# A change to a kernel

A Trainium2 kernel in raw Bass. Each change is traced through the code before it is run; then its result is given, and at the end why.

## The inputs

From the reference program:

~~~python
D_MODEL = 1024
BATCH = 1
SEQ = 256
DEPTH = 2
POOL_WINDOWS = (2, 4, 8, 16)
POOL_GROUP = D_MODEL // 8
POOL_WIDTH = POOL_GROUP * len(POOL_WINDOWS)
SSM_D_INNER = D_MODEL
SSM_HEAD_DIM = 64
SSM_HEADS = SSM_D_INNER // SSM_HEAD_DIM
SSM_GROUPS = 2
SSM_STATE = 128
SSM_CONV = 4
SSM_CHUNK = 128
SSM_CONV_DIM = SSM_D_INNER + 2 * SSM_GROUPS * SSM_STATE
EVEN_IN = POOL_WIDTH + SSM_D_INNER + SSM_CONV_DIM + SSM_HEADS
EVEN_MIX = POOL_WIDTH + SSM_D_INNER
FOX_HEADS = 8
FOX_HEAD_DIM = 64
FOX_WIDTH = FOX_HEADS * FOX_HEAD_DIM
MLA_HEADS = 8
MLA_NOPE = 64
MLA_ROPE = 32
MLA_V = 64
MLA_Q_RANK = 512
MLA_KV_RANK = 256
ROPE_THETA = 10000.0
ODD_IN = 3 * FOX_WIDTH + FOX_HEADS + MLA_Q_RANK + MLA_KV_RANK + MLA_ROPE
ODD_MIX = FOX_WIDTH + MLA_HEADS * MLA_V
ATTN_BLOCK = 128
D_FF = -(-8 * D_MODEL // (3 * 256)) * 256
DEEPNORM_ALPHA = (2 * DEPTH) ** 0.25
DEEPNORM_BETA = (8 * DEPTH) ** -0.25
N_EVEN = (DEPTH + 1) // 2
N_ODD = DEPTH // 2
LN_EPS = 1e-5
RMS_EPS = 1e-6
def setup_inputs(seed=0):
    out = dict(first_inputs(seed))
    for name, value in second_inputs(seed + 1).items():
        if name != "x":
            out[name + "_2"] = value
    return out
def setup_inputs(seed=0):
    import zlib
    import numpy as np
    out = dict(_drawn_inputs(seed))
    spreads = {}
    factors = {'pool_scale': 3.017,
     'conv_b': 8.0,
     'q_norm_w': 8.0,
     'kv_norm_w': 7.732,
     'norm_gains_2': 4.045}
    for name, (base, spread) in spreads.items():
        noise = np.random.default_rng([zlib.crc32(name.encode()), seed]).standard_normal(out[name].shape)
        drawn = base * np.exp(spread * noise) if base else spread * noise
        out[name] = jnp.asarray(drawn.astype(out[name].dtype))
    for name, factor in factors.items():
        out[name] = (out[name] * factor).astype(out[name].dtype)
    return out
~~~

## The kernel

This version passes the check below. Parts that the changes do not touch are left out, as marked.

~~~python
from contextlib import ExitStack
import numpy as np
import concourse.bass as bass
from concourse import mybir
F32 = mybir.dt.float32
F32R = mybir.dt.float32r
ALU = mybir.AluOpType
ACT = mybir.ActivationFunctionType
AX = mybir.AxisListType
P = 128
S = 256
D = 1024
KT = D // P
CH = 2048
RING = 3
HEADS = 16
FOX_H = 8
MLA_H = 8
D_FF = 2816
D_FF2 = 4096
ALPHA = (2 * 2) ** 0.25
LN_EPS = 1e-5
RMS_EPS = 1e-6
NEG = -1e30
CONST_COLS = {}
# ... lines 26 to 30 left out
CONST_W = _at
ROPE_ROW = 64
def shape_constants():
    c = np.zeros((P, CONST_W), np.float32)
    def put(name, a):
        o, w = CONST_COLS[name]
        c[:a.shape[0], o:o + w] = a
# ... lines 38 to 56 left out
    put("inv_count", np.tile(np.concatenate([1 / np.minimum(t + 1, w) for w in (2, 4, 8, 16)])[None], (P, 1)).astype(np.float32))
    return c
def build(nc, A, out, stop=None):
    ctx = ExitStack()
    with ctx:
        def sb(name, shape, dt=F32, stack=ctx):
            return stack.enter_context(nc.sbuf_tensor(name, shape, dt))
        sems = {}
        def sem(name):
            if name not in sems:
                sems[name] = ctx.enter_context(nc.semaphore(name))
            return sems[name]
# ... lines 69 to 115 left out
        lmat = sq[:, :, :].rearrange("p k (a s) -> p (k a) s", a=2)
        rows = [sb(f"vec_rows{i}", [P, P]) for i in range(3)]
        pool_w_sb = sb("pool_w_sb", [P, 4, P])
        with ExitStack() as odd:
            qz = sb("qz", [P, FOX_H, S], F32, odd)
            kf = sb("kf", [P, 4, S], F32, odd)
            v_tok = sb("v_tok", [P, 2, 512], F32, odd)
            neg_f = sb("neg_f", [P, S], F32, odd)
            cq = sb("cq", [P, 4, S], F32, odd)
            cq_hi = sb("cq_hi", [P, 4, S], F32R, odd)
            cq_lo = sb("cq_lo", [P, 4, S], F32R, odd)
            ckv = sb("ckv", [P, 2, S], F32, odd)
            ckv_hi = sb("ckv_hi", [P, 2, S], F32R, odd)
            ckv_lo = sb("ckv_lo", [P, 2, S], F32R, odd)
            qm = sb("qm", [96, MLA_H, S], F32, odd)
            km = sb("km", [96, MLA_H, S], F32, odd)
            kr = sb("kr", [96, 2, S], F32, odd)
            vm_tok = sb("vm_tok", [P, 2, 512], F32, odd)
            row_max = sb("row_max", [P, 2, 2], F32, odd)
            row_sum = sb("row_sum", [P, 2, 2], F32, odd)
        kr_cos, kr_rot = x_dec[:, 768:1024], kr[:, 1, :]
        hid_flat = hid[:, :, :, :].rearrange("p a b s -> p (a b s)")
        prob = hid_flat[:, 0:768].rearrange("p (a n) -> p a n", a=2)
        prob_t = hid_flat[:, 768:1536].rearrange("p (a n) -> p a n", a=2)
        sc_sb = x_dec[:, 0:768].rearrange("p (a n) -> p a n", a=2)
        with ExitStack() as conv2:
            ada_raw = sb("ada_raw", [P, 2, CH], F32, conv2)
            ada_acc = sb("ada_acc", [P, 3, CH], F32, conv2)
            c_sb = sb("c_sb", [P, 2, 2, S], F32, conv2)
            b_sb = sb("b_sb", [P, 2, 2, S], F32, conv2)
            cv = sb("cv", [P, 2, 2, 1 + S + 1], F32, conv2)
            cv_acc = sb("cv_acc", [P, 2, 2, S], F32, conv2)
        def cst(name, rows_=P):
            o, w = CONST_COLS[name]
            return const[0:rows_, o:o + w]
        ident, triu = cst("ident"), cst("triu")
        def vec(t, c):
            return vecs[:, t, c:c + 1]
        PS = ctx.enter_context(nc.psum_tensor("PS", [P, 8, 512], F32))
        ACC = [PS[:, n // 2, (n % 2) * S:(n % 2) * S + S] for n in range(8)]
        def bank2(b):
            return PS[:, b, :].rearrange("p (a s) -> p a s", a=2)
        chunks = []
        first = {}
        def col_chunk(w, k, c0, n, copies=1):
            chunks.append((w[0:k * P, c0:c0 + n].rearrange("(k p) n -> p k n", p=P), k, n, copies))
        def row_chunk(w, r0):
            chunks.append((w[r0:r0 + 2 * P, :].rearrange("(k p) n -> p k n", p=P), 2, D, 1))
        E_IN, O_IN = A["even_w_in"][0], A["odd_w_in"][0]
        XBC0, DT0 = 512 + 1024, 512 + 1024 + 1536
        first["even"] = len(chunks)
        col_chunk(E_IN, 8, DT0, 16, 8)
        for c in (XBC0 + 1024, XBC0 + 1280, XBC0, XBC0 + 256, XBC0 + 512, XBC0 + 768, 0, 256, 512, 768, 1024, 1280):
            col_chunk(E_IN, 8, c, 256)
        first["even_out"] = len(chunks)
        for q in range(6):
            row_chunk(A["even_w_out"][0], 2 * P * q)
        def ffn_chunks(name, gate, up, down, n):
            first[name] = len(chunks)
            col_chunk(gate, 8, 0, 256)
            col_chunk(up, 8, 0, 256)
            for i in range(1, n):
                col_chunk(gate, 8, 256 * i, 256)
                col_chunk(up, 8, 256 * i, 256)
                row_chunk(down, 256 * (i - 1))
            row_chunk(down, 256 * (n - 1))
        NF = D_FF // 256
        ffn_chunks("ffn0", A["ffn_w_gate"][0], A["ffn_w_up"][0], A["ffn_w_down"][0], NF)
        first["odd"] = len(chunks)
        col_chunk(O_IN, 8, 1536, 8, 16)
        for c in (512, 768, 0, 256, 1024, 1280, 1544, 1800, 2056):
            col_chunk(O_IN, 8, c, 256)
        col_chunk(O_IN, 8, 2312, 32, 3)
        chunks.append((A["w_uq"][0][:, 0:384].rearrange("(k p) n -> p k n", p=P), 4, 384, 1))
        chunks.append((A["w_uq"][0][:, 384:768].rearrange("(k p) n -> p k n", p=P), 4, 384, 1))
        chunks.append((A["w_ukv"][0].rearrange("(k p) n -> p k n", p=P), 2, 1024, 1))
        first["odd_out"] = len(chunks)
        for q in range(4):
            row_chunk(A["odd_w_out"][0], 2 * P * q)
        ffn_chunks("ffn1", A["ffn_w_gate"][1], A["ffn_w_up"][1], A["ffn_w_down"][1], NF)
        first["sc"] = len(chunks)
        SC_IN = A["sc_w_in_2"][0]
        for q in range(4):
            for part in (1, 2, 0):
                col_chunk(SC_IN, 8, part * D + 256 * q, 256)
            if q:
                row_chunk(A["sc_w_out_2"][0], 256 * (q - 1))
        row_chunk(A["sc_w_out_2"][0], 768)
        first["mlp"] = len(chunks)
        NM = D_FF2 // 256
        col_chunk(A["mlp_w_in_2"][0], 8, 0, 256)
        for i in range(1, NM):
            col_chunk(A["mlp_w_in_2"][0], 8, 256 * i, 256)
            row_chunk(A["mlp_w_out_2"][0], 256 * (i - 1))
        row_chunk(A["mlp_w_out_2"][0], 256 * (NM - 1))
        first["end"] = len(chunks)
        order = ["even", "ffn0", "odd", "ffn1", "sc", "mlp", "end"]
        n_chunks = first[order[order.index(stop) + 1]] if stop else len(chunks)
        last_stage = order.index(stop) if stop else len(order) - 1
        def on(stage):
            return order.index(stage) <= last_stage
        def slot(t, c):
            _, k, n, copies = chunks[c]
            n *= 1 if t is raw else copies
            return t[:, c % RING, 0:k * n].rearrange("p (k n) -> p k n", k=k)
        def split_view(t, c):
            _, k, n, copies = chunks[c]
            if copies == 1:
                return slot(t, c)
            if t is raw:
                return slot(t, c).rearrange("p k (o n) -> p k o n", o=1).to_broadcast([P, k, copies, n])
            return slot(t, c).rearrange("p k (o n) -> p k o n", o=copies)
        raw_landed = [sem(f"raw_landed{i}") for i in range(RING)]
        hi_split, lo_split, chunk_used = sem("hi_split"), sem("lo_split"), sem("chunk_used")
        NORM_TILES = {"ssm": 8, "ln0": 8, "ln1": 8, "qn": 4, "kvn": 2, "ln2": 8, "ln3": 8, "pre": 8, "post": 8,
                      "preff": 8, "postff": 8}
        def norm_incs(name, kind):
            pairs = NORM_TILES[name] // 2
            if kind in ("resid", "scaled_r"):
                return 4 if name in LNS else 0
            if kind == "folded":
                return 0 if name in ("qn", "kvn") else 5 if name in LNS else 3
            if kind == "small":
                return 4 if name in LNS else 0
            if kind in ("hi", "full", "lo"):
                return 0 if name in ("ln3", "post", "postff") else 2 * pairs if kind == "hi" else pairs
            return pairs if kind in ("sq", "scaled") else 1
        def norm(name, kind, n):
            before = 0
            for other in NORM_TILES:
                if other == name:
                    return sem(f"norm_{kind}"), before + n
                before += norm_incs(other, kind)
        NORM_BANKS = {"qn": (7, 7), "kvn": (7, 7), "ln2": (1, 2)}
        LNS = {"ln0": (60, 76), "ln1": (92, 108), "ln2": (68, 84), "ln3": (100, 116)}
        EVEN_STEPS = [("proj", p) for p in range(2, 7)] + [
            ("small", 0), ("proj", 7), ("head", 0), ("proj", 8), ("bcast", 0), ("proj", 9), ("state", 0), ("proj", 10),
            ("y", 0), ("proj", 11), ("head", 1), ("bcast", 1), ("pool", 0), ("proj", 12), ("pool", 1), ("y", 1)]
        ODD_STEPS = [("proj", p) for p in range(2, 7)] + [
            ("proj", 7), ("att", 0), ("proj", 8), ("att", 1), ("proj", 9), ("qn_sum", 0), ("att", 2), ("qn_out", 0),
            ("proj", 10), ("att", 3), ("kvn_sum", 0), ("att", 4), ("kvn_out", 0), ("uq", 0), ("att", 5), ("uq", 1),
            ("att", 6)] + [("mla", i) for i in range(5)] + [("att", 7)] + [
            ("mla", i) for i in range(5, 11)] + [("att", 8), ("att", 9), ("rows", 0), ("att", 10), ("rows", 1), ("att", 11),
            ("rows", 2), ("att", 12), ("att", 13), ("rows", 3), ("att", 14), ("rows", 4), ("att", 15), ("att", 16),
            ("rows", 5), ("att", 17)]
        MLA_ORDER = ["kr", "q0", "k0", "k1", "q1", "k2", "k3", "q2", "v0", "q3", "v1"]
        MLA_FILLS = [f for f in range(11, 26) if f not in (12, 14, 25)]
        def wait_fill_read(eng, f):
            kind = MLA_ORDER[f - 15] if f >= 15 else ""
            if kind == "kr":
                eng.wait_ge(sem("kr_sum"), 1)
            elif kind.startswith("q"):
                eng.wait_ge(sem("qm_rot"), int(kind[1]) + 1)
            else:
                eng.wait_ge(sem("odd_evac"), f + 1 - len([m for m in MLA_ORDER[:max(f - 15, 0)] if m == "kr" or m[0] == "q"]))
        def wait_fill(eng, f):
            if f in MLA_FILLS:
                eng.wait_ge(sem("mla_fill"), MLA_FILLS.index(f) + 1)
            else:
                eng.wait_ge(chunk_used, first["odd"] + {12: 12, 14: 13, 25: 14}.get(f, f + 1))
        ACC_ENDS = ["even_out", "ffn0", "odd_out", "ffn1", "sc", "mlp"]
        def wait_acc(eng, which, q):
            if q < 3:
                eng.wait_ge(sem("acc_done"), 3 * ACC_ENDS.index(which) + q + 1)
            else:
                order_ = ["even", "even_out", "ffn0", "odd", "odd_out", "ffn1", "sc", "mlp", "end"]
                eng.wait_ge(chunk_used, first[order_[order_.index(which) + 1]])
        ADA_N = 3 * KT
        def ada_step(dve, n):
            b, k = n // KT, n % KT
            dve.wait_ge(sem(f"ada_landed{n % 2}"), 16 * (n // 2 + 1))
            if k:
                dve.wait_ge(sem("ada_fma"), n)
                dve.scalar_tensor_tensor(out=ada_acc[:, b, :], in0=ada_raw[:, n % 2, :], scalar=silu_c[:, k:k + 1],
                                         in1=ada_acc[:, b, :], op0=ALU.mult, op1=ALU.add).then_inc(sem("ada_fma"), 1)
            else:
                dve.tensor_scalar(ada_acc[:, b, :], ada_raw[:, n % 2, :], silu_c[:, k:k + 1], None, ALU.mult)\
                    .then_inc(sem("ada_fma"), 1)
        def conv_silu(act, p):
            t = 8 + 2 * (p - 1) if p <= 2 else 2 * (p - 3)
            act.wait_ge(sem("conv_done"), p)
            act.activation(xbc[:, t:t + 2, :], conv_acc[:, p % 2, :, :], ACT.Silu).then_inc(sem("xbc_ready"), 1)
        v1, v2, v3 = rows
        vector_rows = (
            (v1, 0, 48, A["conv_w"][0].rearrange("j (t p) -> (j t) p", p=P)),
            (v1, 48, 12, A["conv_b"][0].rearrange("(t p) -> t p", p=P)),
            (v1, 60, 16, A["ln_mix_g"].rearrange("l (t p) -> (l t) p", p=P)),
            (v1, 76, 16, A["ln_mix_b"].rearrange("l (t p) -> (l t) p", p=P)),
            (v1, 92, 16, A["ln_ffn_g"].rearrange("l (t p) -> (l t) p", p=P)),
            (v1, 108, 16, A["ln_ffn_b"].rearrange("l (t p) -> (l t) p", p=P)),
            (v2, 0, 4, A["pool_scale"][0].rearrange("(t p) -> t p", p=P)),
            (v2, 4, 8, A["ssm_norm_w"][0].rearrange("(t p) -> t p", p=P)),
            (v2, 12, 4, A["q_norm_w"][0].rearrange("(t p) -> t p", p=P)),
            (v2, 16, 2, A["kv_norm_w"][0].rearrange("(t p) -> t p", p=P)),
            (v2, 18, 32, A["norm_gains_2"][0].rearrange("i (t p) -> (i t) p", p=P)),
            (v2, 50, 24, A["sc_conv_2"][0].rearrange("j (t p) -> (j t) p", p=P)),
            (v3, 0, 48, A["ada_b_2"][0].rearrange("(t p) -> t p", p=P)),
            (v3, 48, 8, A["c_2"][0].rearrange("(t p) -> t p", p=P)))
        block = ctx.enter_context(nc.Block())
        @block.sync
        def _(sp):
            for t in range(2):
                sp.dma_start(sq[:, 4 * t:4 * t + 4, :].rearrange("p a s -> p (a s)"),
                             A["x"][0, t * P:(t + 1) * P, :]).then_inc(sem("x_landed"), 16)
            for c in range(n_chunks):
                if c >= RING:
                    sp.wait_ge(lo_split, c - RING + 1)
                sp.dma_start(slot(raw, c), chunks[c][0]).then_inc(raw_landed[c % RING], 16)
            if stop:
                return
            for half in range(2):
                for t in range(2):
                    sp.wait_ge(sem(("out_rows_act", "out_rows_dve")[t]), half + 1)
                    sp.dma_start(out[0, t * P:(t + 1) * P, half * 512:half * 512 + 512],
                                 sq[:, 4 * t + 2 * half:4 * t + 2 * half + 2, :].rearrange("p a s -> p (a s)"))\
                      .then_inc(sem("stored"), 16)
            sp.wait_ge(sem("stored"), 64)
        @block.gpsimd
        def _(pool):
            for dst, o, n, src in vector_rows[6:]:
                pool.dma_start(dst[o:o + n, :], src).then_inc(sem("rows_landed_pool"), 16)
            pool.memset(ones[:, :], 1.0).then_inc(sem("fixed"), 1)
            with nc.allow_non_contiguous_dma(reason="a few small vectors"):
                for i, (name, n) in enumerate((("dt_bias", 16), ("a_log", 16), ("fgate_b", 8))):
                    pool.dma_start(head_vec[0:n, (0, 1, 3)[i]:(0, 1, 3)[i] + 1],
                                   A[name].rearrange("a (h o) -> (a h) o", o=1)).then_inc(sem("heads_landed"), 16)
                for e in range(2):
                    pool.dma_start(d_skip[64 * e:64 * e + 64, :],
                                   A["d_skip"][0:1, e::2].to_broadcast([64, KT])).then_inc(sem("heads_landed"), 16)
            pool.dma_start(pool_w_sb[:, :, :], A["pool_w"][0].rearrange("g c d -> c g d")).then_inc(sem("poolw_landed"), 16)
            for t in (u_pad[:, :, 0:16], win_a[:, :, 0:16], win_b[:, :, 0:16]):
                pool.memset(t, 0.0).then_inc(sem("pad_zero"), 1)
            pool.wait_ge(sem("pad_zero"), 3)
            pool.wait_ge(sem("even_evac"), 8)
            src = u_pad
            for lv, dst in enumerate((win_a, win_b, win_a, win_b)):
                sh = 1 << lv
                pool.tensor_tensor(dst[:, lv:4, 16:16 + S], src[:, lv:4, 16:16 + S], src[:, lv:4, 16 - sh:16 - sh + S],
                                   ALU.add).then_inc(sem("window"), 1)
                pool.wait_ge(sem("window"), lv + 1)
                src = dst
            for g, w in enumerate((2, 4, 8, 16)):
                t = (win_a, win_b)[g % 2]
                if g == 0:
                    pool.wait_ge(sem("const_landed"), 16)
                o = CONST_COLS["inv_count"][0] + 16 * g
                pool.tensor_tensor(t[:, g, 16:32], t[:, g, 16:32], const[:, o:o + 16], ALU.mult).then_inc(sem("window"), 1)
                pool.tensor_scalar(t[:, g, 32:16 + S], t[:, g, 32:16 + S], 1.0 / w, None, ALU.mult).then_inc(sem("window"), 1)
                pool.wait_ge(sem("window"), 4 + 2 * g + 2)
                pool.tensor_tensor(pool_y[:, g, :], t[:, g, 16:16 + S], u_pad[:, g, 16:16 + S], ALU.subtract)\
                    .then_inc(sem("pool_diff"), 1)
            if on("odd"):
                rr = slice(ROPE_ROW, 96)
                cos = cst("cos", 96)[rr, :]
                pool.wait_ge(sem("odd_evac"), 11)
                pool.tensor_tensor(kr_cos[rr, :], kr[rr, 0, :], cos, ALU.mult).then_inc(sem("kr_cos"), 1)
                pool.wait_ge(*norm("kvn", "var", 1))
                for q in range(4):
                    pool.wait_ge(sem("odd_evac"), 12 + q)
                    pool.tensor_tensor(sq[rr, 2 * q:2 * q + 2, :], qm[rr, 2 * q:2 * q + 2, :],
                                       cos.rearrange("p (o s) -> p o s", o=1).to_broadcast([32, 2, S]), ALU.mult)\
                        .then_inc(sem("qm_cos"), 1)
                pool.wait_ge(sem("kr_sum"), 1)
                pool.tensor_copy(km[rr, :, :], kr_rot[rr, :].rearrange("p (o s) -> p o s", o=1)
                                 .to_broadcast([32, MLA_H, S])).then_inc(sem("kr_rot"), 1)
            if on("ffn1"):
                pool.wait_ge(*norm("ln2", "lo", 4))
                for n in range(ADA_N):
                    if n >= 2:
                        pool.wait_ge(sem("ada_fma"), n - 1)
                    pool.dma_start(ada_raw[:, n % 2, :], A["ada_w_2"][0][n % KT * P:(n % KT + 1) * P,
                                                                         n // KT * CH:(n // KT + 1) * CH])\
                        .then_inc(sem(f"ada_landed{n % 2}"), 16)
        @block.tensor
        def _(pe):
            def mm3(dst, c, cols, k, hi, lo, start, stop_, kk=None):
                kk = k if kk is None else kk
                wh, wl = slot(w_hi, c)[:, kk, cols], slot(w_lo, c)[:, kk, cols]
                pe.matmul(dst, wh, hi, start=start, stop=False, skip_group_check=True)
                pe.matmul(dst, wh, lo, start=False, stop=False, skip_group_check=True)
                return pe.matmul(dst, wl, hi, start=False, stop=stop_, skip_group_check=True)
# ... lines 397 to 420 left out
            def rows_acc(c, hi, lo, k_first, k_last, b0=0, halves=(0, 1)):
                if 0 in halves:
                    pe.wait_ge(lo_split, c + 1)
                acc = [PS[:, b0 + n // 2, (n % 2) * S:(n % 2) * S + S] for n in range(8)]
                if k_last:
                    for n in range(8):
                        for kk in range(2):
                            last = mm3(acc[n], c, slice(n * P, n * P + P), 0, hi[:, kk, :], lo[:, kk, :], False, kk == 1, kk=kk)
                        if n in (1, 3, 5):
                            last.then_inc(sem("acc_done"), 1)
                    last.then_inc(chunk_used, 1)
                    return
                for kk in halves:
                    for n in range(8):
                        last = mm3(acc[n], c, slice(n * P, n * P + P), 0, hi[:, kk, :], lo[:, kk, :],
                                   k_first and kk == 0 and n % 2 == 0, False, kk=kk)
                if 1 in halves:
                    last.then_inc(chunk_used, 1)
# ... lines 439 to 456 left out
            def norm_bcast(name):
                bank = NORM_BANKS.get(name, (5, 6))[1]
                pe.wait_ge(*norm(name, "rcp", 1))
                for i in range(4 if name in LNS else 2):
                    last = pe.matmul(PS[:, bank, i * P:(i + 1) * P], rstd[:, i:i + 1].to_broadcast([P, P]), ident,
                                     start=True, stop=True)
                last.then_inc(sem("norm_rb"), 1)
            def norm_scale(name, t=KT):
                norm_sums(name, t)
                norm_bcast(name)
            def ffn(name, base, operand):
                hid_lo_ok = sem(f"{name}_hid_lo")
                def fill(i, c):
                    b = 4 + 2 * (i % 2)
                    col(c, b, x_hi, x_lo)
                    col(c + 1, b + 1, x_hi, x_lo)
# ... lines 473 to 495 left out
            for i, n in enumerate((124, 74, 56)):
                last = pe.transpose(PS[:, 7, i * P:i * P + n], rows[i][0:n, :], ident[0:n, 0:n])
            last.then_inc(sem("vecs_turned"), 1)
            pe.wait_ge(sem("const_landed"), 16)
            def even_proj(p):
                if p >= 9:
                    pe.wait_ge(sem("even_evac"), p - 2)
                elif p == 3:
                    pe.wait_ge(sem("vecs_ready"), 1)
                elif p == 4:
                    pe.wait_ge(sem("dt_raw"), 1)
                elif p > 4:
                    pe.wait_ge(sem("even_evac"), 6 if p == 8 else p - 4)
                col(base + p, 4 + p % 4 if p < 7 else 6 + p % 2, x_hi, x_lo)
# ... lines 510 to 546 left out
                    pe.wait_ge(sem("b_tok_ready"), 1)
                    pe.wait_ge(sem("cb_ready"), 1)
                else:
                    pe.wait_ge(sem("seg_done"), 4)
                for h in range(HEADS):
                    last = pe.matmul(PS[:, h // 4, (h % 4) * P:(h % 4) * P + P],
                                     tok[:, j, 16 + h:17 + h].to_broadcast([P, P]), triu, start=True, stop=True)
                    if h % 4 == 3:
                        last.then_inc(sem("acs_bcast"), 1)
            def even_state(_):
                pe.wait_ge(sem("xdec_ready"), 1)
                for g in range(2):
                    pe.matmul(PS[:, 4 + g, :], b_tok[:, g * P:(g + 1) * P], x_dec[:, g * 512:(g + 1) * 512],
                              start=True, stop=True).then_inc(sem("state_done"), 1)
            def even_y(j):
                pe.wait_ge(sem("lmat_ready"), 2 * j + 2)
                if j:
                    pe.wait_ge(sem("xdt_ready"), 4)
                    pe.wait_ge(sem("cdec_ready"), 2)
                else:
                    pe.wait_ge(sem("state_ready"), 2)
                for k in range(KT):
                    o = (k % 4) * P
                    for e in range(2):
                        h = 2 * k + e
                        dst = PS[64 * e:64 * e + 64, 4 + k // 4, o:o + P]
                        last = pe.matmul(dst, x_dt[:, h * 64:h * 64 + 64], lmat[:, h, :], start=True, stop=j == 0)
                        if j:
                            last = pe.matmul(dst, state[:, h * 64:h * 64 + 64], e_acs[:, h, :], start=False, stop=True)
                    last.then_inc(sem("y_done"), 1)
            def even_pool(i):
                if i == 0:
                    pe.wait_ge(sem("even_evac"), 11)
                    pe.wait_ge(sem("pool_diff"), 4)
                    pe.wait_ge(sem("poolw_landed"), 16)
                else:
                    pe.wait_ge(sem("pool_scaled"), 2)
                for g in (2 * i, 2 * i + 1):
                    last = pe.matmul(PS[:, 7, (g % 2) * S:(g % 2) * S + S], pool_w_sb[:, g, :], pool_y[:, g, :],
                                     start=True, stop=True)
                last.then_inc(sem("pool_done"), 1)
                if i == 1:
                    pe.wait_ge(sem("seg_done"), 8)
                    pe.wait_ge(sem("eacs_done"), 4)
                    pe.wait_ge(sem("pool_lo_ready"), 1)
                    rows_acc(base + 13, pool_hi[:, 0:2, :], pool_lo[:, 0:2, :], True, False)
            for step, arg in EVEN_STEPS:
                {"proj": even_proj, "small": even_small, "head": even_head, "bcast": even_bcast, "state": even_state,
                 "y": even_y, "pool": even_pool}[step](arg)
            pe.wait_ge(sem("pool_lo_ready"), 2)
            rows_acc(base + 14, pool_hi[:, 2:4, :], pool_lo[:, 2:4, :], False, False)
            norm_scale("ssm")
            for q in range(4):
                pe.wait_ge(*norm("ssm", "lo", q + 1))
                rows_acc(base + 15 + q, x_hi[:, 2 * q:2 * q + 2, :], x_lo[:, 2 * q:2 * q + 2, :], False, q == 3)
            norm_scale("ln0")
            if not on("ffn0"):
                return
            ffn("ffn0", first["ffn0"], "ln0")
            norm_scale("ln1")
            if not on("odd"):
                return
            base = first["odd"]
            first_two(base, (4, 5), x_hi, x_lo, norm("ln1", "lo", 0))
            def odd_free(f):
                wait_fill_read(pe, f - 3)
                return 4 + f % 3
            def odd_proj(p):
                bank = odd_free(p) if p > 2 else 6
                if p not in (5, 6):
                    col(base + p, bank, x_hi, x_lo)
                    return
                pe.wait_ge(lo_split, base + p + 1)
                wh, wl = slot(w_hi, base + p), slot(w_lo, base + p)
                for j in range(2):
                    dst = PS[:, bank, j * S:(j + 1) * S]
                    for k in range(KT):
                        xh, xl = x_hi[:, k, j * P:(j + 1) * P], x_lo[:, k, j * P:(j + 1) * P]
                        pe.matmul(dst, xh, wh[:, k, :], start=k == 0, stop=False)
                        pe.matmul(dst, xh, wl[:, k, :], start=False, stop=False)
                        last = pe.matmul(dst, xl, wh[:, k, :], start=False, stop=k == KT - 1)
                last.then_inc(chunk_used, 1)
            def qn_sum(_):
                norm_sums("qn", 4)
            def qn_out(_):
                norm_bcast("qn")
            def kvn_sum(_):
                pe.wait_ge(*norm("qn", "scaled", 2))
                norm_sums("kvn", 2)
            def kvn_out(_):
                norm_bcast("kvn")
            def uq(c):
                pe.wait_ge(lo_split, base + 12 + c)
                if c == 0:
                    pe.wait_ge(*norm("qn", "lo", 2))
                for h in range(4 * c, 4 * c + 4):
                    bank = odd_free(11 + h // 2) if h % 2 == 0 else bank
                    for k in range(4):
                        last = mm3(PS[0:96, bank, (h % 2) * S:(h % 2) * S + S], base + 11 + c,
                                   slice(96 * (h % 4), 96 * (h % 4) + 96), k, cq_hi[:, k, :], cq_lo[:, k, :], k == 0, k == 3)
                    if h == 4 * c + 1:
                        last.then_inc(sem("mla_fill"), 1)
                last.then_inc(chunk_used, 1)
            kv_h, kv_l = (slot(t, base + 13).rearrange("p k (h e) -> p k h e", h=MLA_H) for t in (w_hi, w_lo))
            def mla(i):
                f, kind = 15 + i, MLA_ORDER[i]
                bank = odd_free(f)
                pair = bank2(bank)
                if kind == "kr" or kind[0] == "q":
                    swap = cst("swap", 96)
                    for e in range(1 if kind == "kr" else 2):
                        src = kr[:, 0, :] if kind == "kr" else qm[:, 2 * int(kind[1]) + e, :]
                        last = pe.matmul(pair[0:96, e, :], swap, src, start=True, stop=True)
                elif kind[0] == "k":
                    if kind == "k0":
                        pe.wait_ge(lo_split, base + 14)
                        pe.wait_ge(*norm("kvn", "lo", 1))
                    for e in range(2):
                        h = 2 * int(kind[1]) + e
                        for k in range(2):
                            pe.matmul(pair[0:96, e, :], kv_h[:, k, h, 0:96], ckv_hi[:, k, :], start=k == 0, stop=False)
                            pe.matmul(pair[0:96, e, :], kv_h[:, k, h, 0:96], ckv_lo[:, k, :], start=False, stop=False)
                            last = pe.matmul(pair[0:96, e, :], kv_l[:, k, h, 0:96], ckv_hi[:, k, :], start=False, stop=k == 1)
                else:
                    j = int(kind[1])
                    for k in range(2):
                        xh, xl = ckv_hi[:, k, j * P:(j + 1) * P], ckv_lo[:, k, j * P:(j + 1) * P]
                        pe.matmul(PS[:, bank, :], xh, kv_h[:, k, :, 64:128], start=k == 0, stop=False)
                        pe.matmul(PS[:, bank, :], xh, kv_l[:, k, :, 64:128], start=False, stop=False)
                        last = pe.matmul(PS[:, bank, :], xl, kv_h[:, k, :, 64:128], start=False, stop=k == 1)
                last.then_inc(chunk_used if kind == "v1" else sem("mla_fill"), 1)
            def out_rows(i):
                q, kk = i // 2, i % 2
                if kk == 0:
                    pe.wait_ge(sem("odd_evac"), 21)
                    pe.wait_ge(sem("o_lo"), 2 * q + 2)
                rows_acc(first["odd_out"] + q, x_hi[:, 2 * q:2 * q + 2, :], x_lo[:, 2 * q:2 * q + 2, :], q == 0, False,
                         b0=4, halves=(kk,))
            def scores(a):
                if a >= 2:
                    pe.wait_ge(sem("masked"), 2 * (a - 1))
                if a == 0:
                    pe.wait_ge(sem("neg_f_ready"), 1)
                    pe.wait_ge(sem("odd_evac"), 5)
                if a == FOX_H:
                    pe.wait_ge(sem("odd_evac"), 19)
                    pe.wait_ge(sem("kr_rot"), 1)
                if a >= FOX_H and a % 2 == 0:
                    pe.wait_ge(sem("qm_rot"), (a - FOX_H) // 2 + 1)
                b = a % 2
                for j, kw, o in ((0, P, 0), (1, S, P)):
                    dst = PS[:, b, o:o + kw]
                    qs = slice(j * P, (j + 1) * P)
                    if a < FOX_H:
                        pe.matmul(dst, qz[:, a, qs], kf[:, a // 2, 0:kw], start=True, stop=False)
                        last = pe.matmul(dst, ident[:, a:a + 1].to_broadcast([P, P]), neg_f[:, 0:kw], start=False, stop=True)
                    else:
                        h = a - FOX_H
                        last = pe.matmul(dst, qm[:, h, qs], km[:, h, 0:kw], start=True, stop=True)
                last.then_inc(sem("scored"), 1)
            def turn(a):
                pe.wait_ge(sem("prob_ready"), 2 * a + 2)
                if a >= 1:
                    pe.wait_ge(sem("prob_t_ready"), a)
                for o in (0, P, 2 * P):
                    last = pe.transpose(PS[:, 2, o:o + P], prob[:, a % 2, o:o + P], ident)
                last.then_inc(sem("prob_turned"), 1)
            def attend(a):
                pe.wait_ge(sem("prob_t_ready"), a + 1)
                pair, e = a // 2, a % 2
                if e == 0 and pair >= 1:
                    pe.wait_ge(sem("o_lo"), pair)
                if a in (0, FOX_H):
                    pe.wait_ge(sem("odd_evac"), 21 if a else 7)
                v, h = (v_tok, a) if a < FOX_H else (vm_tok, a - FOX_H)
                pt = prob_t[:, a % 2, :]
                pe.matmul(PS[64 * e:64 * e + 64, 3, 0:S], v[:, 0, h * 64:h * 64 + 64], pt[:, 0:S], start=True, stop=False,
                          skip_group_check=True)
                pe.matmul(PS[64 * e:64 * e + 64, 3, P:S], v[:, 1, h * 64:h * 64 + 64], pt[:, S:384], start=False, stop=True,
                          skip_group_check=True).then_inc(sem("attended"), 1)
            def attention(a):
                if a < 16:
                    scores(a)
                if 1 <= a <= 16:
                    turn(a - 1)
                if a >= 2:
                    attend(a - 2)
            for step, arg in ODD_STEPS:
                {"proj": odd_proj, "att": attention, "qn_sum": qn_sum, "qn_out": qn_out, "kvn_sum": kvn_sum,
                 "kvn_out": kvn_out, "uq": uq, "mla": mla, "rows": out_rows}[step](arg)
            pe.wait_ge(sem("o_lo"), 8)
            rows_acc(first["odd_out"] + 3, x_hi[:, 6:8, :], x_lo[:, 6:8, :], False, True, b0=4)
            norm_scale("ln2")
            if not on("ffn1"):
                return
            ffn("ffn1", first["ffn1"], "ln2")
            if not on("sc"):
                norm_scale("ln3")
                return
            def mod_sums(n0, n1):
                pe.wait_ge(sem("ada_fma"), KT * ((n1 - 1) // 16 + 1))
                for n in range(n0, n1):
                    last = pe.matmul(PS[:, 7, n:n + 1], ada_acc[:, n // 16, (n % 16) * P:(n % 16) * P + P], ones[:, 0:1],
                                     start=True, stop=True)
                last.then_inc(sem("mod_done"), 1)
            norm_sums("ln3")
            mod_sums(0, 4)
            norm_bcast("ln3")
            mod_sums(4, 24)
            norm_scale("pre")
            base = first["sc"]
            c, f = base, 0
            for q in range(4):
                for part in range(3):
                    if q == 0 and part < 2:
                        if part == 0:
                            first_two(base, (4, 5), x_hi, x_lo, norm("pre", "lo", 0))
                        c, f = c + 1, f + 1
                        continue
                    if f == 3:
                        pe.wait_ge(sem("mod_evac"), 2)
                    if f >= 4:
                        pe.wait_ge(sem(("sc_evac_c", "cv_ready", "sc_evac_b")[(f - 4) % 3]), (f - 4) // 3 + 1)
                    col(c, 4 + f % 4, x_hi, x_lo)
                    c, f = c + 1, f + 1
                if q:
                    pe.wait_ge(sem("sc_lo"), q)
                    rows_acc(c, hid_hi[:, (q - 1) % 2, :, :], hid_lo[:, (q - 1) % 2, :, :], q == 1, False)
                    c += 1
            pe.wait_ge(sem("sc_lo"), 4)
            rows_acc(c, hid_hi[:, 1, :, :], hid_lo[:, 1, :, :], False, True)
            mod_sums(24, 32)
            norm_scale("post")
            mod_sums(32, 48)
            norm_scale("preff")
            if not on("mlp"):
                return
            base = first["mlp"]
            first_two(base, (4, 5), x_hi, x_lo, norm("preff", "lo", 0))
            for i in range(1, NM):
                if i > 1:
                    col(base + 1 + 2 * (i - 1), 4 + i % 3, x_hi, x_lo)
                pe.wait_ge(sem("mlp_lo"), i)
                rows_acc(base + 2 + 2 * (i - 1), hid_hi[:, (i - 1) % 3, :, :], hid_lo[:, (i - 1) % 3, :, :], i == 1, False)
            pe.wait_ge(sem("mlp_lo"), NM)
            rows_acc(base + 1 + 2 * (NM - 1), hid_hi[:, (NM - 1) % 3, :, :], hid_lo[:, (NM - 1) % 3, :, :], False, True)
            norm_scale("postff")
            for k in range(KT):
                pe.wait_ge(sem("final_x"), k + 1)
                for t in range(2):
                    last = pe.transpose(PS[:, 2 * t + k // 4, (k % 4) * P:(k % 4) * P + P], x[:, k, t * P:(t + 1) * P], ident)
                if k % 4 == 3:
                    last.then_inc(sem("out_turned"), 1)
        @block.scalar
        def _(act):
            done = [0]
            def split(upto):
                while done[0] <= min(upto, n_chunks - 1):
                    c = done[0]
                    act.wait_ge(raw_landed[c % RING], 16 * (c // RING + 1))
                    if c >= RING:
                        act.wait_ge(chunk_used, c - RING + 1)
                    act.activation(split_view(w_hi, c), split_view(raw, c), ACT.Copy).then_inc(hi_split, 1)
                    done[0] += 1
            def squares(name, src, t=KT, ready=None):
                for q in range(t // 2):
                    if ready:
                        act.wait_ge(ready[0], ready[1] + q + 1)
                    act.activation(sq[:, 2 * q:2 * q + 2, :], src[:, 2 * q:2 * q + 2, :], ACT.Square)\
                       .then_inc(sem("norm_sq"), 1)
            def norm_std(name, eps=RMS_EPS, width=D, bank=5):
# ... lines 818 to 827 left out
            def norm_stats(name, src, eps=RMS_EPS, ready=None, upto=None):
                squares(name, src, KT, ready)
                if upto is not None:
                    split(upto)
                norm_std(name, eps)
            def eps_col(eps):
                return eps_sb[:, 0:1] if eps == LN_EPS else eps_sb[:, 1:2]
            def operand_hi(name, src, dst, gains, biases, t=KT):
                for k in range(t):
                    if k % 2 == 0:
                        act.wait_ge(*norm(name, "scaled", k // 2 + 1))
                    act.activation(dst[:, k, :], src[:, k, :], ACT.Identity, scale=gains(k),
                                   bias=biases(k) if biases else 0.0).then_inc(sem("norm_hi"), 1)
# ... lines 841 to 891 left out
            def even_small(_):
                conv_silu(act, 6)
                act.wait_ge(sem("b_turned"), 1)
                act.activation(b_tok[:, :], PS[:, 1, 0:S], ACT.Copy).then_inc(sem("b_tok_ready"), 1)
            def even_head(j):
                if j == 0:
                    act.wait_ge(sem("acs_ready"), 2)
                    act.activation(decay[:, 1, :], decay[:, 0, :], ACT.Exp).then_inc(sem("decay_ready"), 1)
            def even_pool(i):
                act.wait_ge(sem("pool_done"), i + 1)
                for g in (2 * i, 2 * i + 1):
                    act.activation(pool_y[:, g, :], PS[:, 7, (g % 2) * S:(g % 2) * S + S], ACT.Identity, scale=vec(1, g))\
                       .then_inc(sem("pool_scaled"), 1)
                act.wait_ge(sem("pool_scaled"), 2 * i + 2)
                act.activation(pool_hi[:, 2 * i:2 * i + 2, :], pool_y[:, 2 * i:2 * i + 2, :], ACT.Copy)\
                   .then_inc(sem("pool_hi_ready"), 1)
# ... lines 908 to 923 left out
            def even_state(_):
                for g in range(2):
                    act.wait_ge(sem("state_done"), g + 1)
                    act.activation(state[:, g * 512:(g + 1) * 512], PS[:, 4 + g, :], ACT.Copy)\
                       .then_inc(sem("state_ready"), 1)
            even_proj(1)
            for step, arg in EVEN_STEPS:
                if step == "pool":
                    if arg == 1:
                        even_pool(1)
                    continue
                {"proj": even_proj, "small": even_small, "head": even_head, "bcast": even_bcast, "state": even_state,
                 "y": lambda j: None}[step](arg)
            split(first["even_out"] + 2)
# ... lines 938 to 940 left out
            def layer_norm(name, following, need_hi=True):
                g, b = LNS[name]
                split(first[following] + 1)
                norm_stats(name, r, eps=LN_EPS, ready=norm(name, "resid", 0), upto=first[following] + 2)
                if need_hi:
                    i = list(NORM_TILES).index(name)
                    act.activation(table_sb[:, 11 + i:12 + i], eps_sb[:, 0:1], ACT.Exp if name == "ln1" else ACT.Silu)
                    operand_hi(name, r, x_hi, lambda k: vec(0, g + k), lambda k: vec(0, b + k))
# ... lines 949 to 986 left out
            def qn_sum(_):
                act.wait_ge(sem("odd_evac"), 9)
                squares("qn", cq, 4)
                norm_std("qn", width=512, bank=7)
            def qn_out(_):
                operand_hi("qn", cq, cq_hi, lambda k: vec(1, 12 + k), None, 4)
            def kvn_sum(_):
                act.wait_ge(sem("odd_evac"), 10)
                act.wait_ge(*norm("qn", "var", 1))
                squares("kvn", ckv, 2)
                act.wait_ge(*norm("qn", "rcp", 1))
                norm_std("kvn", width=256, bank=7)
            def kvn_out(_):
                operand_hi("kvn", ckv, ckv_hi, lambda k: vec(1, 16 + k), None, 2)
            def uq(c):
                split(base + 13 + c)
                for f in (11 + 2 * c, 12 + 2 * c):
                    wait_fill(act, f)
                    act.activation(qm[:, 2 * (f - 11):2 * (f - 11) + 2, :], bank2(4 + f % 3)[0:96], ACT.Copy,
                                   scale=96 ** -0.5).then_inc(sem("odd_evac"), 1)
            def mla(i):
                f, kind = 15 + i, MLA_ORDER[i]
                if kind == "kr" or kind[0] == "q":
                    return
                wait_fill(act, f)
                if kind[0] == "k":
                    h = 2 * int(kind[1])
                    ins = act.activation(km[0:64, h:h + 2, :], bank2(4 + f % 3)[0:64], ACT.Copy)
                else:
                    ins = act.activation(vm_tok[:, int(kind[1]), :], PS[:, 4 + f % 3, :], ACT.Copy)
                ins.then_inc(sem("odd_evac"), 1)
            def exps(a):
                for j, kw, o in ((0, P, 0), (1, S, P)):
                    act.wait_ge(sem("neg_max"), a + 1)
                    if a >= 2 and j == 0:
                        act.wait_ge(sem("prob_turned"), a - 1)
                    act.activation(prob[:, a % 2, o:o + kw], sc_sb[:, a % 2, o:o + kw], ACT.Exp,
                                   bias=row_max[:, a % 2, j:j + 1], accum_out=row_sum[:, a % 2, j:j + 1])\
                       .then_inc(sem("exped"), 1)
            def o_hi(pair):
                act.wait_ge(sem("attended"), 2 * pair + 2)
                act.activation(x_hi[:, pair, :], PS[:, 3, 0:S], ACT.Copy).then_inc(sem("o_hi"), 1)
# ... lines 1029 to 1041 left out
            for step, arg in ODD_STEPS:
                {"proj": odd_proj, "att": attention, "qn_sum": qn_sum, "qn_out": qn_out, "kvn_sum": kvn_sum,
                 "kvn_out": kvn_out, "uq": uq, "mla": mla, "rows": lambda _: None}[step](arg)
            layer_norm("ln2", "ffn1")
            if not on("ffn1"):
# ... lines 1047 to 1098 left out
        def _(dve):
            done = [0]
            steps = [0]
            def split(upto):
                while done[0] <= min(upto, n_chunks - 1):
                    c = done[0]
                    dve.wait_ge(hi_split, c + 1)
                    dve.tensor_tensor(split_view(w_lo, c), split_view(raw, c), split_view(w_hi, c).bitcast(F32), ALU.subtract)\
                       .then_inc(lo_split, 1)
                    done[0] += 1
            def link(ins):
                steps[0] += 1
                ins.then_inc(sem("dve_link"), 1)
                dve.wait_ge(sem("dve_link"), steps[0])
            def resid(name, which):
                if name in ("ln1", "ln3"):
                    dve.wait_ge(sem("ffn0_hid_lo" if name == "ln1" else "ffn1_hid_lo"), NF)
                for q in range(4):
                    wait_acc(dve, which, q)
                    dve.scalar_tensor_tensor(out=r[:, 2 * q:2 * q + 2, :], in0=x[:, 2 * q:2 * q + 2, :], scalar=ALPHA,
                                             in1=bank2(q + (4 if which == "odd_out" else 0)), op0=ALU.mult, op1=ALU.add).then_inc(sem("norm_resid"), 1)
                    if q % 2:
                        fold_resid(name, q // 2)
            def fold_resid(name, q):
                dve.wait_ge(*norm(name, "resid", 2 * q + 2))
                dve.tensor_tensor(hid[:, q, :, :], r[:, 4 * q:4 * q + 2, :], r[:, 4 * q + 2:4 * q + 4, :], ALU.add)\
                   .then_inc(sem("norm_folded"), 1)
            def fold_squares(name):
                done_ = 2 if name in LNS else 0
                for q in range(1, 4):
                    dve.wait_ge(*norm(name, "sq", q + 1))
                    if q > 1:
                        dve.wait_ge(*norm(name, "folded", done_ + q - 1))
                    dve.tensor_tensor(hid[:, 2, :, :], sq[:, 0:2, :] if q == 1 else hid[:, 2, :, :],
                                      sq[:, 2 * q:2 * q + 2, :], ALU.add).then_inc(sem("norm_folded"), 1)
            def take_acc(name, which):
                for q in range(4):
                    wait_acc(dve, which, q)
                    dve.tensor_copy(r[:, 2 * q:2 * q + 2, :], bank2(q)).then_inc(sem(f"{name}_taken"), 1)
# ... lines 1138 to 1189 left out
                def low(q):
                    dve.wait_ge(*norm(name, "full", q + 1))
                    dve.wait_ge(*norm(name, "hi", 2 * q + 2))
                    dve.tensor_tensor(lo[:, 2 * q:2 * q + 2, :], full[:, 2 * q:2 * q + 2, :],
                                      hi[:, 2 * q:2 * q + 2, :].bitcast(F32), ALU.subtract).then_inc(sem("norm_lo"), 1)
# ... lines 1195 to 1300 left out
            def even_small(_):
                dve.wait_ge(sem("tok_turned"), 1)
                dve.tensor_copy(tok[:, :, :], PS[:, 0, 0:64].rearrange("p (j c) -> p j c", j=2)).then_inc(sem("tok_ready"), 1)
                dve.wait_ge(sem("cb_done"), 1)
                dve.tensor_copy(cb[:, :, :], PS[:, 2, :].rearrange("p (q s) -> p q s", q=4)).then_inc(sem("cb_ready"), 1)
            def by_head(t, n=8):
                return t.rearrange("p (h o) -> p h o", o=1).to_broadcast([P, n, 64])
# ... lines 1308 to 1327 left out
            def even_pool(i):
                two = slice(2 * i, 2 * i + 2)
                dve.wait_ge(sem("pool_hi_ready"), i + 1)
                dve.tensor_tensor(pool_lo[:, two, :], pool_y[:, two, :], pool_hi[:, two, :].bitcast(F32), ALU.subtract)\
                   .then_inc(sem("pool_lo_ready"), 1)
# ... lines 1333 to 1354 left out
            def even_y(j):
                for k in range(KT):
                    dve.wait_ge(sem("y_done"), 8 * j + 4 * (k // 4) + 4)
                    dve.scalar_tensor_tensor(out=r[:, k, j * P:(j + 1) * P], in0=xbc[:, k, j * P:(j + 1) * P],
                                             scalar=d_skip[:, k:k + 1], in1=PS[:, 4 + k // 4, (k % 4) * P:(k % 4) * P + P],
                                             op0=ALU.mult, op1=ALU.add).then_inc(sem("y_ready"), 1)
            even_proj(1)
            for step, arg in EVEN_STEPS:
                {"proj": even_proj, "small": even_small, "head": even_head, "bcast": even_bcast,
                 "state": lambda _: None, "y": even_y, "pool": lambda i: even_pool(1) if i else None}[step](arg)
            dve.wait_ge(sem("y_ready"), 16)
# ... lines 1366 to 1388 left out
            def qn_sum(_):
                inverse_std("qn")
            def qn_out(_):
                dve.wait_ge(*norm("qn", "rb", 1))
                operand_tail("qn", cq, r, cq_hi, cq_lo, lambda k: vec(1, 12 + k), None, 4)
            def kvn_sum(_):
                inverse_std("kvn")
            def kvn_out(_):
                dve.wait_ge(*norm("kvn", "rb", 1))
                dve.wait_ge(*norm("qn", "lo", 2))
                operand_tail("kvn", ckv, r, ckv_hi, ckv_lo, lambda k: vec(1, 16 + k), None, 2)
            rr = slice(ROPE_ROW, 96)
            def mla(i):
                f, kind = 15 + i, MLA_ORDER[i]
                sin, scratch = cst("sin", 96)[rr, :], r[rr, 4:6, :]
# ... lines 1404 to 1408 left out
                elif kind[0] == "q":
# ... lines 1410 to 1412 left out
                    if q:
                        dve.wait_ge(sem("qm_rot"), q)
                    link(dve.tensor_tensor(scratch, bank2(4 + f % 3)[rr],
                                           sin.rearrange("p (o s) -> p o s", o=1).to_broadcast([32, 2, S]), ALU.mult))
                    dve.wait_ge(sem("qm_cos"), q + 1)
                    dve.tensor_tensor(qm[rr, two, :], sq[rr, two, :], scratch, ALU.add).then_inc(sem("qm_rot"), 1)
            def masked(a):
                dve.wait_ge(sem("scored"), a + 1)
# ... lines 1421 to 1429 left out
            def normalised(a):
                b = a % 2
                dve.wait_ge(sem("exped"), 2 * a + 2)
                link(dve.reciprocal(row_sum[:, b, :], row_sum[:, b, :]))
                for j, kw, o in ((0, P, 0), (1, S, P)):
                    dve.tensor_scalar(prob[:, b, o:o + kw], prob[:, b, o:o + kw], row_sum[:, b, j:j + 1], None, ALU.mult)\
                       .then_inc(sem("prob_ready"), 1)
            def o_low(pair):
                dve.wait_ge(sem("o_hi"), pair + 1)
                dve.tensor_tensor(x_lo[:, pair, :], PS[:, 3, 0:S], x_hi[:, pair, :].bitcast(F32), ALU.subtract)\
                   .then_inc(sem("o_lo"), 1)
            def attention(a):
                if a < 16:
                    masked(a)
                    normalised(a)
                if a >= 3 and a % 2:
                    o_low((a - 3) // 2)
                if a in (7, 8, 12):
                    split(base + {7: 15, 8: 16, 12: 17}[a])
            for step, arg in ODD_STEPS:
                {"proj": lambda p: split(base + p + 2), "att": attention, "qn_sum": qn_sum, "qn_out": qn_out,
                 "kvn_sum": kvn_sum, "kvn_out": kvn_out, "uq": lambda c: split(base + 13 + c), "mla": mla,
                 "rows": lambda _: None}[step](arg)
            layer_norm("ln2", "odd_out", "ffn1")
            if not on("ffn1"):
# ... lines 1455 to 1530 left out
_INS = ["x", "even_w_in", "pool_w", "pool_scale", "conv_w", "conv_b", "dt_bias", "a_log", "d_skip", "ssm_norm_w",
# ... lines 1532 to 1534 left out
def kernel(**inputs):
    import concourse.bacc as bacc
    from concourse.bass_utils import run_bass_kernel_spmd
    nc = bacc.Bacc("TRN2", target_bir_lowering=False, num_devices=1)
    arrays = {name: np.ascontiguousarray(inputs[name]) for name in _INS}
    arrays["consts"] = shape_constants()
    aps = {n: nc.dram_tensor(n, a.shape, mybir.dt.from_np(a.dtype), kind="ExternalInput").ap() for n, a in arrays.items()}
    out = nc.dram_tensor("out", (1, S, D), F32, kind="ExternalOutput").ap()
    build(nc, aps, out)
    result = run_bass_kernel_spmd(nc, [arrays], core_ids=[0])
    return result.results[0]["out"]
~~~

## The check

Each version is built for the chip and then run in the instruction-level simulator with its race detector on. The run must end, and the outputs must be finite and agree with the reference within bounds. A version can fail by a data race, a semaphore race, a deadlock, NaN or inf, wrong values, a read of memory that it has not written, or a refusal by the build. The simulator fills memory that was never written with NaN and refuses most reads of bytes that still belong to an earlier tile.

## Change 1, to the kernel above

~~~diff
--- before.py
+++ after.py
@@ -253,9 +253,9 @@
             ("y", 0), ("proj", 11), ("head", 1), ("bcast", 1), ("pool", 0), ("proj", 12), ("pool", 1), ("y", 1)]
         ODD_STEPS = [("proj", p) for p in range(2, 7)] + [
             ("proj", 7), ("att", 0), ("proj", 8), ("att", 1), ("proj", 9), ("qn_sum", 0), ("att", 2), ("qn_out", 0),
-            ("proj", 10), ("att", 3), ("kvn_sum", 0), ("att", 4), ("kvn_out", 0), ("uq", 0), ("att", 5), ("uq", 1),
+            ("proj", 10), ("att", 3), ("uq", 0), ("kvn_sum", 0), ("att", 4), ("kvn_out", 0), ("att", 5), ("uq", 1),
             ("att", 6)] + [("mla", i) for i in range(5)] + [("att", 7)] + [
-            ("mla", i) for i in range(5, 11)] + [("att", 8), ("att", 9), ("rows", 0), ("att", 10), ("rows", 1), ("att", 11),
+            ("mla", i) for i in range(5, 11)] + [("att", 8), ("rows", 0), ("att", 9), ("att", 10), ("rows", 1), ("att", 11),
             ("rows", 2), ("att", 12), ("att", 13), ("rows", 3), ("att", 14), ("rows", 4), ("att", 15), ("att", 16),
             ("rows", 5), ("att", 17)]
         MLA_ORDER = ["kr", "q0", "k0", "k1", "q1", "k2", "k3", "q2", "v0", "q3", "v1"]
@@ -679,6 +679,7 @@
                 q, kk = i // 2, i % 2
                 if kk == 0:
                     pe.wait_ge(sem("odd_evac"), 21)
+                    pe.wait_ge(sem("qm_rot"), 4)
                     pe.wait_ge(sem("o_lo"), 2 * q + 2)
                 rows_acc(first["odd_out"] + q, x_hi[:, 2 * q:2 * q + 2, :], x_lo[:, 2 * q:2 * q + 2, :], q == 0, False,
                          b0=4, halves=(kk,))
~~~

### Trace

1. The diff, in order.
 - `ODD_STEPS`, first line: `("uq", 0)` moves from after `("kvn_out", 0)` to directly after `("att", 3)`. Every engine's dispatch loop over this list is affected: chunks base+11 to base+13, banks 6 and 4, `qm`, `mla_fill`, `chunk_used`, `odd_evac`.
 - `ODD_STEPS`, second line: `("rows", 0)` moves ahead of `("att", 9)`. It touches banks 4 to 7 and chunk base+14.
 - `out_rows` gains `pe.wait_ge(sem("qm_rot"), 4)` where `kk == 0`.

2. PE `uq(0)` inputs. It waits `lo_split` base+12 and `norm("qn","lo",2)`. DVE reaches `split(base + p + 2)` = base+12 at proj 10, giving lo_split base+13. The qn lows come from DVE `qn_out`, before proj 10. `low(q)` waits the "hi" increments, so cq_hi is covered too. All of this precedes uq 0 in DVE's list.

3. PE `uq(0)` banks. h=0 gives f=11, bank 4+11%3=6; `wait_fill_read(8)` needs odd_evac 9. h=2 gives f=12, bank 4; fill 9 needs odd_evac 10. The evacuations of fills 0 to 10 are in left-out lines of ACT. The printed ACT `kvn_sum` and `uq` add none below 12, and ACT `qn_sum` already waits for 9. The exact step of the tenth is unseen; proj 10 still precedes uq 0.

4. Can ACT stick in `uq(0)`? `split(base+13)` needs, for c=base+12, chunk_used base+10; for c=base+13, chunk_used base+11, which PE proj 10 gives. The raw load of base+13 waits lo_split base+11, already met. Then f=11 waits mla_fill 1 and f=12 waits chunk_used base+12; both come from PE uq 0, which needs nothing of kvn. The evacuations raise odd_evac to 13. DVE `uq` only splits base+13, fed by this ACT split. No cycle.

5. Is weight reuse safe? Slot (base+13)%3 held base+10. ACT's overwrite waits for proj 10 to be used, and DVE's w_lo write follows through hi_split. PE reads of base+11 use another slot.

6. kvn now follows uq 0. PE `kvn_sum` waits qn scaled 2 and uses bank 7, apart from 6 and 4. ACT's squares into `sq[:,0:2]` wait qn var 1. Could Pool write `sq` too early, since odd_evac 12 now comes sooner? Pool executes `pool.wait_ge(*norm("kvn", "var", 1))` before its q loop, so the kvn sums have finished with sq. `r` use by kvn still waits qn lo 2. Bodies of norm_sums, inverse_std and operand_tail are partly left out; their relative sequence is unchanged.

7. uq 1 after att 5. f=13, bank 5, needs odd_evac 11; f=14, bank 6, needs odd_evac 12, the f=11 evacuation now earlier. It waits lo_split base+13, supplied already. MLA_FILLS puts 13 at index 1, so mla_fill 2: increment order 11, 13, 15... is kept. chunk_used stays base+12, base+13, base+14.

8. rows 0 before att 9. It starts groups in banks 4 to 7. Last fills are v0 (f=23, bank 6), q3 (f=24, bank 4) and v1 (f=25, bank 5). odd_evac total: 11 + 4 + 6 = 21, so ACT has evacuated k and v. DVE reads q3 from bank 4 and signals only qm_rot. Previously att 9's `turn(8)` waited prob_ready 18, later than DVE's mla steps; that cover is gone. The new wait qm_rot 4 is incremented after `link` has completed the bank read, replacing it. Bank 7 was last read for kvn scaling, ordered by PE's kvn lo 1 wait at k0.

9. Could that wait hang? DVE runs q3 (mla 9) before att 8; Pool's qm_cos 4 needs odd_evac 15, from uq 1. PE has issued all mla before rows 0. o_lo 2 comes from DVE att 5. lo_split base+15 comes from `split(base+15)` at DVE att 7, needing chunk_used base+13 for its last hi half. ACT's matching split lies in left-out attention lines, but PE's att 8 waits masked 14 and rows follows it; rows 0 itself releases no chunk (halves (0,)).

10. Rows-0 operands: x_hi/x_lo tiles 0, 1, kk=0 only. Attention stays in banks 0 to 3. `start` at even n clears bits of banks 4 to 7 only; odd n then overwrites, as the Trainium skill's PSUM page states for clear bits. rows 1 continues with kk=1.

11. Weighing: no fault is found. The riskiest access is the rows-0 matmul into bank 4 against DVE's q3 read, closed by `pe.wait_ge(sem("qm_rot"), 4)`. Residual doubt is ACT's unseen odd_proj and attention lines. A pass is expected.

Verdict before the run: it passes the check (chance of passing: 93 in 100).

### Result

The version passed the check.

## Why change 1 passed

A near version failed with a data race:

~~~text
PsumBankConflict: PSUM bank conflict (core 0): PE WRITE(PS) and the earlier DVE READ(PS) both use PSUM bank 4, partitions 64-95, and nothing orders them: the earlier instruction is DVE instruction #385 and engine PE is only synchronized with DVE instructions through #384.
Prior Instruction I-10460 : DVE TensorTensor wait:S[qm_rot]>=3 out=[dt.float32@r_set+132096:[[2048, 32], [1, 512]]] in=[dt.float32@PS_set+264192:[[4096, 32], [1, 512]], dt.float32@const_set+93184:[[1440, 32], [0, 2], [1, 256]]] op=AluOpType.mult  update:S[dve_link]++1
[cut]
~~~

From that version to this one:

~~~diff
--- before.py
+++ after.py
@@ -680,4 +680,5 @@
                 if kk == 0:
                     pe.wait_ge(sem("odd_evac"), 21)
+                    pe.wait_ge(sem("qm_rot"), 4)
                     pe.wait_ge(sem("o_lo"), 2 * q + 2)
                 rows_acc(first["odd_out"] + q, x_hi[:, 2 * q:2 * q + 2, :], x_lo[:, 2 * q:2 * q + 2, :], q == 0, False,
~~~

The change moves `("rows", 0)` ahead of `("att", 9)`, so its matmuls start new groups in banks 4 to 7 sooner. The place that could most easily break is bank 4. The last fill there is q3 (f=24, 4 + 24 % 3 = 4), and DVE reads it with `bank2(4 + f % 3)[rr]` and reports only through `qm_rot`. The wait `odd_evac` 21 covers ACT's copies alone.

In the older order, `turn(8)` in att 9 waited `prob_ready` 18, which DVE reaches after mla 9. Att 8 reaches only `prob_ready` 16, from att 7, before q3.

The added `pe.wait_ge(sem("qm_rot"), 4)` restores the order: the fourth increment is q3's ADD, issued after `link` has waited for the product that reads the bank.

The near version lacks that line. Its message names a DVE TensorTensor with `wait:S[qm_rot]>=3`, op mult, on bank 4, partitions 64-95: q3's product. PE was synchronized through #384 only. That fits v1's `wait_fill_read(22)`, which asks for `qm_rot` 3. The rule, that two engines on one bank and quadrant must be ordered, comes from the message and from the Trainium skill's PSUM page.

Moving `("uq", 0)` is safe on the printed waits: lows of qn, fills 8 and 9, and chunk counts all precede it.

On a chip. No chip run of this version is shown, and a pass in the simulator leaves that open.

The trace in hindsight. The forecast was right. Step 8 decided it: q3 in bank 4, the lost cover of `prob_ready` 18, and the new wait.

Step 9 is false in "lo_split base+15 comes from `split(base+15)` at DVE att 7, needing chunk_used base+13". It comes from `uq(1)`, whose `split(base+13+c)` is split(base+14) and brings `lo_split` to base+15; the hi half of base+14 needs `chunk_used` base+12. ACT's matching split is printed in its own `uq`, so the doubt about left-out attention lines was not needed there.

Step 3's tenth evacuation, step 6's kvn bodies and step 8's bank 7 scaling rested on left-out lines; the pass settles those doubts for the simulator only.

To carry over. When a PE step that starts new PSUM groups moves earlier, list every engine that last read each of its banks. Check that a remaining wait covers each reader's last read, since a count kept by one engine does not cover another's reads unless that engine had waited for them.
